# A change to a kernel

A Trainium2 kernel in Tile. Each change is traced through the code before it is run; then its result is given, and at the end why.

## The inputs

From the reference program:

~~~python
D_MODEL = 1024
BATCH = 1
SEQ = 256
DEPTH = 2
DEC_BATCH = 8
DEC_SEQ = 4
PAST_LEN = 2048
PAGE_SIZE = 128
N_MIXERS = 2
N_GDN_LAYERS = (DEPTH + 1) // 2
N_SSM_LAYERS = DEPTH // 2
CONV_WIDTH = 4
EPS = 1e-6
GDN_QK_HEADS = 8
GDN_V_HEADS = 16
GDN_HEAD_DIM = 128
GDN_QK_DIM = GDN_QK_HEADS * GDN_HEAD_DIM
GDN_V_DIM = GDN_V_HEADS * GDN_HEAD_DIM
GDN_CONV_DIM = 2 * GDN_QK_DIM + GDN_V_DIM
GDN_PROJ = GDN_CONV_DIM + GDN_V_DIM + 2 * GDN_V_HEADS
GDN_CHUNK = 64
SSM_D_INNER = 2 * D_MODEL
SSM_HEAD_DIM = 64
SSM_HEADS = SSM_D_INNER // SSM_HEAD_DIM
SSM_GROUPS = 4
SSM_STATE = 128
SSM_CONV_DIM = SSM_D_INNER + 2 * SSM_GROUPS * SSM_STATE
SSM_PROJ = SSM_D_INNER + SSM_CONV_DIM + SSM_HEADS
SSM_CHUNK = 64
FFN_HIDDEN = ((-(-8 * D_MODEL // 3) + 255) // 256) * 256
kernel_name = "hybrid_gdn_ssd_adaln_decode_step"
~~~

The reference program's inputs, by name, type and shape:

~~~text
x_prompt: float32 [1, 256, 1024]
x_sample: float32 [8, 4, 1024]
c_prompt: float32 [1, 1024]
c_sample: float32 [8, 1024]
state_gdn: float32 [1, 8, 16, 128, 128]
state_gdn_conv: float32 [1, 8, 3, 4096]
state_ssm: float32 [1, 8, 32, 64, 128]
state_ssm_conv: float32 [1, 8, 3, 3072]
w_mod: float32 [2, 1024, 6144]
b_mod: float32 [2, 6144]
norm_mix: float32 [2, 1024]
norm_ffn: float32 [2, 1024]
norm_final: float32 [1024]
gdn_w_in: float32 [1, 1024, 6176]
gdn_conv_w: float32 [1, 4, 4096]
gdn_a_log: float32 [1, 16]
gdn_dt_bias: float32 [1, 16]
gdn_norm: float32 [1, 128]
gdn_w_out: float32 [1, 2048, 1024]
ssm_w_in: float32 [1, 1024, 5152]
ssm_conv_w: float32 [1, 4, 3072]
ssm_conv_b: float32 [1, 3072]
ssm_a_log: float32 [1, 32]
ssm_dt_bias: float32 [1, 32]
ssm_d: float32 [1, 32]
ssm_norm: float32 [1, 2048]
ssm_w_out: float32 [1, 2048, 1024]
ffn_w_gate_up: float32 [2, 1024, 5632]
ffn_w_down: float32 [2, 2816, 1024]
~~~

## The kernel

This version passes the check below. Parts that the changes do not touch are left out, as marked.

~~~python
from contextlib import ExitStack, contextmanager
import concourse.bass as bass
import concourse.tile as tile
from concourse import mybir
from concourse._compat import with_exitstack
F32 = mybir.dt.float32
F32R = mybir.dt.float32r
I32 = mybir.dt.int32
AF = mybir.ActivationFunctionType
ALU = mybir.AluOpType
ADD, SUB, MUL, MIN, MAX = ALU.add, ALU.subtract, ALU.mult, ALU.min, ALU.max
P = 128
# ... lines 13 to 15 left out
NB = 8
DM = 1024
# ... lines 18 to 20 left out
EPS = 1e-6
@with_exitstack
def tile_hybrid_step(ctx: ExitStack, tc: tile.TileContext, I, O):
    nc = tc.nc
    V, S, G, T, SY = nc.vector, nc.scalar, nc.gpsimd, nc.tensor, nc.sync
    const = ctx.enter_context(tc.tile_pool(name="const", bufs=1))
    wp = ctx.enter_context(tc.tile_pool(name="wp", bufs=1))
    psd = ctx.enter_context(tc.tile_pool(name="psd", bufs=3, space=bass.MemoryType.PSUM))
    psm = ctx.enter_context(tc.tile_pool(name="psm", bufs=2, space=bass.MemoryType.PSUM))
    half = []
    pss = ctx.enter_context(tc.tile_pool(name="pss", bufs=1, space=bass.MemoryType.PSUM))
    dram = ctx.enter_context(tc.tile_pool(name="dram", bufs=1, space=bass.MemoryType.DRAM))
    def pm(shape, name, tag="f"):
        if tag == "m" and half:
            if len(half) == 1:
                half.append(psm.tile([P, 512], F32, tag="m", name=name))
# ... lines 37 to 50 left out
    def mm(out, lhsT, rhs, start=True, stop=True):
        return T.matmul(out, lhsT=lhsT, rhs=rhs, start=start, stop=stop)
    def burst(calls):
        first = calls[0]()
        with tc.issue_after(first.ins), tc.high_priority(offset=4000):
            for c in calls[1:]:
                c()
    def stt(out, a, s, b, o0, o1):
        return V.scalar_tensor_tensor(out=out, in0=a, scalar=s, in1=b, op0=o0, op1=o1)
    def tt(out, a, b, op):
        V.tensor_tensor(out=out, in0=a, in1=b, op=op)
    def ts(out, a, s1, s2, o0, o1=ALU.bypass):
        V.tensor_scalar(out=out, in0=a, scalar1=s1, scalar2=s2, op0=o0, op1=o1)
    def act(out, a, f, bias=0.0, scale=1.0, accum=None):
        if accum is None:
            return S.activation(out=out, in_=a, func=f, bias=bias, scale=scale)
        else:
            return S.activation(out=out, in_=a, func=f, bias=bias, scale=scale, accum_out=accum)
    def cp(out, a):
        S.activation(out=out, in_=a, func=AF.Copy)
# ... lines 71 to 77 left out
    eps = const.tile([P, 1], F32, name="eps")
    def sel(ap, pattern, base, cm, op=ALU.is_ge, fill=0.0):
        G.affine_select(out=ap, in_=ap, pattern=pattern, compare_op=op, fill=fill, base=base,
                        channel_multiplier=cm)
# ... lines 82 to 122 left out
    def mod_steps(l, s, m):
        pmod = pss.tile([P, 256], F32, tag="s", name=f"mod{l}{s}")
        rs_ = []
        for k in range(KD):
            r = spare.pop(0)() if spare else raw_tile(f"wm{l}{s}{k}")
            SY.dma_start(r, I["w_mod"][l, k * P:(k + 1) * P, s * DM:(s + 1) * DM])
            rs_.append(r)
            if k % 2:
                burst([lambda q=q, k=k, r=r_: mm(pmod[32 * q:32 * q + 32, :], csT[:, k, :], r[:, 256 * q:256 * q + 256],
# ... lines 132 to 141 left out
        tt(m.rearrange("p (q h) r -> p h q r", h=2),
           pt.rearrange("p h (q r) -> p h q r", q=4)[:, :, :, 0:9],
           bmodT[:, l, s, :].rearrange("p (q h) -> p h q", h=2).unsqueeze(3).to_broadcast([P, 2, 4, 9]), ADD)
        if s in (1, 4):
            nw = nmix(l) if s == 1 else nffn(l)
            stt(m, m, 1.0, nw.unsqueeze(2).to_broadcast([P, KD, 9]), ADD, MUL)
        yield
    mod = {(l, s): const.tile([P, KD, 9], F32, name=f"modT{l}{s}") for l in range(2) for s in range(6)}
    todo = []
    def queue_mods(l, ss_):
        for s in ss_:
            todo.append(mod_steps(l, s, mod[l, s]))
    done = [0]
    def fill(n=1):
        while n > 0 and todo:
            try:
                next(todo[0])
                n -= 1
                done[0] += 1
            except StopIteration:
                todo.pop(0)
# ... lines 163 to 166 left out
    class Norm:
        def add(self, k):
# ... lines 169 to 174 left out
            if k < KD - 1:
                tt(self.acc, self.acc, sq, ADD)
                if k == 3:
                    act(lnw, self.acc[:, 0:1], AF.Ln, bias=eps)
                return
            self.ss = pm([P, NT], "ss", "f" if half else "m")
            mm(self.ss, ones, self.acc, stop=False)
# ... lines 182 to 189 stand in the diff
            t = sqt("hs")[:, 0:256].rearrange("p (k t) -> p k t", k=KD)
            t4 = t.rearrange("p k (b t) -> p k b t", t=4)
            xs = (x if u is None else u)[:, :, NP_:NT].rearrange("p k (b t) -> p k b t", t=4)
            bc = lambda a: a[:, :, 1:9].unsqueeze(3).to_broadcast([P, KD, NB, 4])
            tt(t4, xs, bc(A), MUL)
            if u is None:
                tt(t, t, r[:, NP_:NT].unsqueeze(1).to_broadcast([P, KD, NS]), MUL)
# ... lines 197 to 199 left out
            for k in range(KD):
# ... lines 201 to 203 left out
                if u is None:
                    v = sqt("hu")[:, 0:NP_]
                    stt(v, x[:, k, 0:NP_], A[:, k, 0:1], r[:, 0:NP_], MUL, MUL)
                    h = act(hh[:, k, 0:NP_], v, AF.Identity, bias=B[:, k, 0:1])
                    last = stt(hl[:, k, 0:NP_], v, B[:, k, 0:1], hh[:, k, 0:NP_].bitcast(F32), ADD, SUB)
                else:
                    v = u[:, k, 0:NP_]
                    ts(v, v, A[:, k, 0:1], B[:, k, 0:1], MUL, ADD)
# ... lines 212 to 216 left out
        def behind(self):
            with tc.issue_after(self.after[0].ins), tc.issue_after(self.after[1].ins), \
                    tc.issue_after(self.mm.ins):
                yield
    def residual(k, ps, gt):
        stt(x[:, k, 0:NP_], ps[:, 0:NP_], gt[:, k, 0:1], x[:, k, 0:NP_], MUL, ADD)
        u = wp.tile([P, NS], F32, tag="ru", name="ru", bufs=2)
        tt(u.rearrange("p (b t) -> p b t", t=4), ps[:, NP_:NT].rearrange("p (b t) -> p b t", t=4),
           gt[:, k, 1:9].unsqueeze(2).to_broadcast([P, NB, 4]), MUL)
        tt(x[:, k, NP_:NT], x[:, k, NP_:NT], u, ADD)
    def chunk_load(W, c0, k0, nk, off=100):
        r = raw_tile("rw")
        n = nk * 256
        SY.dma_start(r[:, :n].rearrange("p (k c) -> p k c", c=256),
# ... lines 231 to 233 left out
        with tc.high_priority(offset=off):
# ... lines 235 to 240 left out
    def dense_chunk(ps, W, c0, k0, nk, kr, xh, xl):
        wh, wl = early.pop((c0, k0), None) or chunk_load(W, c0, k0, nk)
# ... lines 243 to 259 left out
    def weave(*work):
        work = [(w[0], w[1], w[2] if len(w) > 2 else 0) for w in work if w[0] is not None]
        top = max(n for _, n, _ in work)
        done = [0] * len(work)
        for i in range(1, top + 1):
            for w, (g, n, off) in enumerate(work):
                while done[w] * top < i * n:
                    done[w] += 1
                    if off:
                        with tc.high_priority(offset=off):
                            next(g, None)
                    else:
                        next(g, None)
        for g, _, off in work:
            for _ in g:
                pass
    def mix(a, na, b, nb):
        j = 0
        for i in range(na):
            next(a, None)
            yield
            while (j + 1) * na <= (i + 1) * nb:
                next(b, None)
                j += 1
                yield
        yield from a
        yield from b
    def take(g, n):
        for _ in range(n):
            next(g, None)
            yield
    def mods(n):
        for _ in range(n):
            fill(1)
            yield
    def chain_gens(*gens):
        for g in gens:
            yield from g
    def plan(text, kinds):
        gens, n = [], 0
        for w in text.split():
            make, steps = kinds[w[0]]
            gens.append(make(int(w[1:])))
            n += steps or int(w[1:])
        return chain_gens(*gens), n
    def load32(W, c0):
        r = raw_tile("rw32")
        rv = r[:, :KD * 32].rearrange("p (k c) -> p k c", c=32)
        SY.dma_start(rv, W[:, c0:c0 + 32].rearrange("(k p) c -> p k c", p=P))
# ... lines 309 to 317 left out
    def dense32(W, c0, xh, xl):
        ps = psd.tile([P, NT], F32, tag="d", name="pd")
        whv, wlv = early.pop((c0, 32), None) or load32(W, c0)
# ... lines 321 to 324 left out
        return ps
    def masked_blocks(t, src):
        sv = src.rearrange("p q (b t) -> p b q t", t=4)
        G.tensor_copy(t[:, 0:924].rearrange("p (b y) -> p b y", y=132)[:, :, 0:128].rearrange(
# ... lines 329 to 345 stand in the diff
        q = sp.tile([P, n], F32, tag=nm + "q", name="spq")
        p = sp.tile([P, n], F32, tag=nm + "p", name="spp")
        ts(m, y, 0.0, None, MAX)
        stt(e, y, -1.0, y, MUL, MIN)
        act(e, e, AF.Exp)
        ts(q, e, 2.0, None, ADD)
# ... lines 352 to 354 left out
        ts(p, q, 1.0 / 17.0, None, MUL)
        for k in range(7, 0, -1):
            stt(p, p, 1.0 / (2 * k + 1), q, ADD, MUL)
        stt(p, p, 1.0, e, ADD, MUL)
        stt(y, p, 2.0, m, MUL, ADD)
# ... lines 360 to 367 left out
    class Conv:
        def __init__(self, sp, cw, hist_src, nblk, out_p, out_s, bias):
            self.sp, self.cw, self.bias = sp, cw, bias
# ... lines 371 to 373 left out
        def flush(self):
            if self.late is not None:
# ... lines 376 to 381 left out
                for k in range(4):
                    c0 = g * 512 + k * P
                    SY.dma_start(self.out_p[:, c0:c0 + P], ot[32 * k:32 * k + 3])
                    SY.dma_start(self.out_s[:, :, c0:c0 + P].rearrange("b s c -> (b s) c"), ot[32 * k + 3:32 * k + 27])
        def group(self, g):
            sp = self.sp
            ht = hcs[g % 2]
            for k in range(4):
                c0 = g * 512 + k * P
                SY.dma_start(ht[32 * k:32 * k + 24], self.hist_src[:, :, c0:c0 + P].rearrange("b s c -> (b s) c"))
# ... lines 392 to 398 left out
        def block(self, ps, c):
# ... lines 400 to 407 left out
            ev = e[:, 259:315].rearrange("p (b s) -> p b s", s=7)
            G.tensor_copy(ev[:, :, 0:3], hist[:, c % 4, :].rearrange("p (b s) -> p b s", s=3))
            with tc.high_priority(offset=20):
# ... lines 411 to 436 left out
        act(t, z, AF.Tanh, scale=0.5)
# ... lines 438 to 464 left out
    def gdn(gt1, nrm):
# ... lines 466 to 468 left out
        gp = gst.enter_context(tc.tile_pool(name="gp", bufs=1))
        sp = gst.enter_context(tc.tile_pool(name="gsp", bufs=2))
# ... lines 471 to 515 left out
        cumd = dram.tile([16, 256], F32, name="cumd")
# ... lines 517 to 530 left out
        nb = gp.tile([P, 2, 16], F32, name="nb")
# ... lines 532 to 541 left out
        cbs = gp.tile([P, 4, P], F32, name="cbs")
# ... lines 543 to 554 left out
        ss = gp.tile([P, 2, 18], F32, name="ssq")
# ... lines 556 to 568 left out
        for h in range(2):
# ... lines 570 to 574 left out
            ts(em[:, h, :], ec[:, 1, 16:20], mh, None, MUL)
# ... lines 576 to 578 left out
        def sumsq(x, o, src):
            act(junk, src, AF.Square, accum=ss[:, x, o:o + 1])
# ... lines 581 to 604 left out
        def v_pair(j):
# ... lines 606 to 609 left out
            for e in range(2):
                vf.append(sp.tile([P, 256], F32, tag="kf", name="vf"))
# ... lines 612 to 620 left out
        def s0_products(r, km):
            for h in range(2):
                for x_ in range(2):
                    o = 512 * h + 16 * (h if x_ == 0 else 1 - h)
                    G.tensor_copy(
                        km[:, o:o + 528].rearrange("p (b y) -> p b y", y=132)[:, :, 0:128].rearrange(
# ... lines 627 to 640 stand in the diff
            big = lambda tag, name, n=1024: p1.tile([P, n], F32, tag=tag, name=name)
            v32 = lambda a: a.rearrange("p (n i) -> p n i", i=32)
            Kt = [big(f"kt{c}", "Kt", 1056)[:, 0:1024].rearrange("p (h k) -> p h k", h=8) for c in range(2)]
            KA = p1.tile([P, 2, P], F32, name="KA")
            ksr = p1.tile([P, 8, NS], F32, name="ksr")
            D = v32(big("kt2", "D"))
            for b in range(4):
                SY.dma_start(D[32 * b:32 * b + 32], cumq[b].partition_broadcast(32))
            tt(D, D, nb.rearrange("p c h -> p (c h)").unsqueeze(2).to_broadcast([P, 32, 32]), ADD)
            ts(D, D, 0.0, None, MIN)
            eD = act(D, D, AF.Exp)
            with tc.issue_after(eD.ins):
                act(elS, cbs.rearrange("p i (q b t) -> p i q b t", q=4, t=4)[:, :, :, :, 3], AF.Exp)
                for i in range(4):
                    ts(cbs[:, i, :], cbs[:, i, :], nA[:, i:i + 1], 0.0, ADD, MIN)
                act(cbs, cbs, AF.Exp)
            def k_pair(p_):
                ps = []
                yield from dense_g(ps, W, 1024 + p_ * 256, KD, hh, hl)
                kf = []
                for m in range(2):
                    j = 2 * p_ + m
                    kf.append(sp.tile([P, 256], F32, tag="kf", name="kf"))
# ... lines 664 to 670 left out
                    for c in range(2):
                        sumsq(0, 8 * c + 2 * p_ + m, pk[:, c, m, :])
                for c in range(2):
                    cp(Kt[c][:, 2 * p_:2 * p_ + 2, :], pk[:, c])
                yield
            w1, n1 = plan("k0 q0 k1 k3 q1 k2 q2 q3", dict(k=(k_pair, 7), q=(q_pair, 5), z=(z_pair, 5), v=(v_pair, 7)))
            weave((w1, n1 + 1), (mods(8), 12))
            pk = pm([P, 2, P], "pks")
            for r in range(2):
                T.transpose(pk[:, r, :], ksr[:, 4 * r:4 * r + 4, :].rearrange("p q t -> p (q t)"), ident)
                sumsq(0, 16 + r, pk[:, r, :])
            cp(KA, pk)
            ts(ss[:, 0], ss[:, 0], EPS, None, ADD)
            newton_rsqrt(gp, rs, ss[:, 0, :], 18, "n18")
            for c in range(2):
                tt(Kt[c], Kt[c], rs[:, 8 * c:8 * c + 8].unsqueeze(2).to_broadcast([P, 8, P]), MUL)
# ... lines 687 to 692 left out
            tt(KA, KA, rs[:, 16:18].unsqueeze(2).to_broadcast([P, 2, P]), MUL)
# ... lines 694 to 698 left out
            for c in range(2):
                for jg in range(2):
# ... lines 701 to 704 left out
                    for b in range(4):
                        s = slice(32 * b, 32 * b + 32)
                        o = 8 * c + 4 * jg
                        tt(Gd[s, o:o + 4, :], pg[s, :, s], strict32[s].unsqueeze(1).to_broadcast([32, 4, 32]), MUL)
            Dv = D.rearrange("p (n e) i -> p n e i", e=2)
# ... lines 710 to 712 left out
            V.transpose(out=Lt, in_=D.rearrange("p n i -> p i n"))
# ... lines 714 to 716 left out
            for jj in range(31):
# ... lines 718 to 720 left out
                tt(tv, Lt[:, jj + 1:32, jj:jj + 1].to_broadcast([P, n, w]),
                   X[:, jj:jj + 1, 0:w].to_broadcast([P, n, w]), MUL)
# ... lines 723 to 729 left out
            weave((w2, n2), (chain_gens(s0_products(0, kms[0]), s0_products(1, kms[1])), 16))
# ... lines 731 to 734 left out
        ts(ss[:, 1], ss[:, 1], EPS, None, ADD)
        newton_rsqrt(gp, rq, ss[:, 1, :], 18, "n18")
        ts(rq, rq, 128.0 ** -0.5, None, MUL)
# ... lines 738 to 742 left out
        def fac(n):
            return p2.tile([P, 2, 2, P], F32, tag=n, name=n)
        NYs = [p2.tile([P, 2, P], F32, tag=f"NY{i}", name=f"NY{i}", bufs=1) for i in range(2)]
        for t in NYs:
            G.memset(t[:, :, 96:128], 0.0)
        def apply_n(lz, v, tag="f"):
            p = pm([P, 2, P], "pch", tag)
            for e in range(2):
                mm(p[:, e, :], lz[e], v[:, e, :])
            return p
        pres = {}
        def pre(j):
            for b in range(4):
                s = slice(32 * b, 32 * b + 32)
                for t, src in ((yn, Ync), (yd, Ydc)):
                    G.tensor_copy(t[s, :, :, s], src[s].rearrange("p (c h) i -> p c h i", c=2)[:, :, 2 * j:2 * j + 2, :])
            PP, U, Kd = fac("PP"), fac("U"), fac("Kd")
            for e in range(2):
                SY.dma_start(PP[:, :, e, :], cumd[2 * j + e, :].rearrange("(c i) -> c i", c=2).partition_broadcast(P))
            for c in range(2):
                for e in range(2):
                    ts(PP[:, c, e, :], PP[:, c, e, :], nb[:, c, 2 * j + e:2 * j + e + 1], 0.0, ADD, MIN)
            act(PP, PP, AF.Exp)
            pres[j] = (PP, U, Kd)
            for c in range(2):
# ... lines 768 to 773 left out
                gx = lambda x: GM[:, x:x + 1, :].to_broadcast([P, 2, P])
                tt(NN, PP[:, c], gx(0), MUL)
                tt(PP[:, c], PP[:, c], gx(1), MUL)
                pt = pm([P, P], "pkt2", "m")
                T.transpose(pt, kq(c, j, 0), ident)
                for e in range(2):
                    h = 2 * j + e
                    act(Kd[:, c, e, :], pt, AF.Copy, scale=bte[:, c, h:h + 1])
# ... lines 782 to 787 left out
                G.tensor_copy(U[:, c, :, 0:32], yd[:, c, :, 0:32])
                v = yd[:, c]
                for o in (32, 64, 96):
# ... lines 791 to 794 left out
                    tt(U[:, c, :, o:], yd[:, c, :, o:], p[:, :, o:], SUB)
                    v = U[:, c]
                yield
        def scan(j):
            vt, zs = vts.pop(j), zss.pop(j)
            PP, U, Kd = pres.pop(j)
# ... lines 801 to 804 left out
            for c in range(2):
                if c == 1:
# ... lines 807 to 809 left out
                    for e in range(2):
                        stt(vt[:, 1, e, :], pq[:, e, :], hs_(ec, 1, e), vt[:, 1, e, :], MUL, ADD)
                p = two("pe", U[:, c], vt[:, c])
# ... lines 813 to 815 left out
                pS = two("pS", Kd[:, c], ep)
                yield
                Sn = p2.tile([P, 2, P], F32, tag="S", name="Sn")
                if c == 0:
                    cp(Sn, pS)
                else:
                    for e in range(2):
                        stt(Sn[:, e, :], S1[:, e, :], el1[:, 2 * j + e:2 * j + e + 1], pS[:, e, :], MUL, ADD)
                    SY.dma_start(O[2][0, 0, 2 * j:2 * j + 2].rearrange("h k v -> k h v"), Sn)
                    pq2 = pm([P, 2, P], "pq2", "m")
                    mm(pq2, kq(1, j, 1), S1)
                    yield
                    qo = p2.tile([P, 2, P], F32, tag="qo", name="qo", bufs=1)
                    for e in range(2):
                        act(qo[:, e, :], pq2[:, e, :], AF.Copy, scale=hs_(ec, 0, e))
                po = two("po2", PP[:, c], ep)
                yield
                if c == 0:
                    cp(o[:, c], po)
                else:
                    tt(o[:, c], po, qo, ADD)
                for e in range(2):
                    act(junk, o[:, c, e, :], AF.Square, accum=oss[:, c, e:e + 1])
# ... lines 839 to 841 left out
            rsel = lambda a: a[:, j:16:8].unsqueeze(2).to_broadcast([P, 2, 2])
            tt(oss, oss, rsel(rq2), MUL)
            f4 = lambda a: a.rearrange("p a b -> p (a b)")
            ts(f4(oss), f4(oss), 1.0 / P, EPS, MUL, ADD)
            newton_rsqrt(p2, f4(rr), f4(oss), 4, "n4")
            tt(rr, rr, rsel(rq), MUL)
            for c in range(2):
                for e in range(2):
                    ts(o[:, c, e, :], o[:, c, e, :], rr[:, c, e:e + 1], None, MUL)
            yield
            for c in range(2):
# ... lines 853 to 858 left out
                stt(zc, pO, nwg, zc, MUL, MUL)
# ... lines 860 to 865 left out
        def sample(r):
# ... lines 867 to 871 left out
            cb = cbs[:, 2 * r:2 * r + 2, :]
            NN = p2.tile([P, 2, P], F32, tag="NN", name="NNs", bufs=1)
            gx = lambda x: GM[:, x:x + 1, :].to_broadcast([P, 2, P])
# ... lines 875 to 887 left out
            for e in range(2):
                i = 2 * r + e
                stt(R[:, e, :], R[:, e, :], em[:, 0, i:i + 1], Vs[:, e, :], MUL, ADD)
                stt(R[:, e, :], qo[:, e, :], em[:, 1, i:i + 1], R[:, e, :], MUL, ADD)
            for e in range(2):
                act(qo[:, e, :], pq[:, e, :], AF.Copy, scale=ec[:, 0, 16 + 2 * r + e:17 + 2 * r + e])
# ... lines 894 to 900 left out
            t2 = c1("ss")
# ... lines 902 to 911 left out
            ts(oss, oss, rq2[:, 16 + r:17 + r], 1.0 / P, MUL, MUL)
            ts(oss, oss, EPS, None, ADD)
            rr = p2.tile([P, 2], F32, tag="srr", name="srr")
            newton_rsqrt(p2, rr, oss, 2, "n2")
            ts(rr, rr, rq[:, 16 + r:17 + r], None, MUL)
            pO = pm([P, 2, P], "spO")
            for e in range(2):
                ts(qo[:, e, :], qo[:, e, :], rr[:, e:e + 1], None, MUL)
# ... lines 920 to 922 left out
            stt(zv, pO.rearrange("p e t -> p (e t)"), nwg, zv, MUL, MUL)
# ... lines 924 to 933 left out
        class OV:
            def __init__(self, i):
                self.i = i
            def __getitem__(self, k):
                return ogt[k[1] // 2][self.i][:, k[1] % 2, :]
        proj = out_proj(I["gdn_w_out"][0], ((0, 8), (8, 16)), 16, OV(0), OV(1), gt1, nrm)
        run = lambda g: [None for _ in g]
        run(pre(0))
        fk = dict(v=(v_pair, 7), z=(z_pair, 5), m=(mods, 0), s=(sample, 9), p=(lambda n: take(proj, n), 0),
                  o=(lambda n: sample_out(n // 100, range(n // 10 % 10, n % 10)), 1))
        for j, (line, more) in enumerate((
                ("v2 m4 v3", 3),
                ("v4 m1 m3 z4", 6),
                ("m4 s0 v5", -2),
# ... lines 948 to 953 left out
            weave((scan(j), 14), (pre(j + 1) if j < 7 else None, 13), (fl, n + more))
# ... lines 955 to 960 left out
    def hold(nrm, tiles):
        spare.extend(tiles)
        fill(3)
        with tc.issue_after(nrm.mm.ins):
            fill(4)
    def ffn(l, gt2, prev, nrm, late, n_late, n_mods):
# ... lines 967 to 971 left out
        def main():
            for p_ in range(KF // 2):
                pg, pu, gs = [], [], []
                yield from dense_g(pg, W, p_ * 256, KD, hh, hl)
                for m in range(2):
                    t = fp.tile([P, NT], F32, tag="gs", name="gs", bufs=4)
                    act(t, pg[m], AF.Silu)
                    gs.append(t)
# ... lines 980 to 988 left out
        with prev.behind():
            next(work)
        fill(n_mods[0])
        n_mods[1] = n_mods[1] if l == 0 else 96 - done[0]
        weave((main(), 136), (work, n_late), (mods(n_mods[1]), n_mods[1] + n_mods[2]) if n_mods[1] > 0 else (None, 0))
# ... lines 994 to 1001 left out
    def pattern(lp, src, outs, coefs, n, nm, vw=None):
        t = late_tile(lp, nm)
# ... lines 1004 to 1011 left out
    def late_gdn(fst):
        lp = fst.enter_context(tc.tile_pool(name="lateg", bufs=1))
# ... lines 1014 to 1047 left out
        for b in range(NB):
# ... lines 1049 to 1052 left out
            for r in range(2):
                s0 = late_tile(lp, "s0u").bitcast(F32)
# ... lines 1055 to 1067 left out
    def ssm(gt1, nrm):
        W = I["ssm_w_in"][0]
        gst = ExitStack()
        gp = gst.enter_context(tc.tile_pool(name="sp0", bufs=1))
# ... lines 1072 to 1092 left out
        ecA = gp.tile([P, 8], F32, name="ecA")
        sp = gst.enter_context(tc.tile_pool(name="sp1", bufs=2))
        cumd = dram.tile([32, 256], F32, name="scumd")
# ... lines 1096 to 1106 left out
                def tile(shape, dtype=F32, tag=None, name=None):
                    i = 0 if at_[0] + shape[1] <= 768 else 1
                    o = at_[i]
                    at_[i] += shape[1]
                    return room[i][0:shape[0], o:o + shape[1]]
# ... lines 1112 to 1193 left out
        def x_pair(g, h2):
            if h2 == 0:
                xfs[g] = sp.tile([P, 4, NP_], F32, tag="xf", name="xf")
                xts[g] = sp.tile([P, 2, 4, P], F32, tag="xt", name="xt")
            xf, xt = xfs[g], xts[g]
            ps = []
            yield from dense_g(ps, W, 2048 + (4 * g + 2 * h2) * P, KD, hh, hl)
            for m in range(2):
                pp = 2 * h2 + m
                at = cv.block(ps[m], 4 * g + pp)
                cv.silu(at, xf[:, pp, :], xsA[:, pp, g, :])
# ... lines 1205 to 1210 left out
            for c in range(2):
                tt(xt[:, c, 2 * h2:2 * h2 + 2, :].rearrange("p k (e y) -> p (k e) y", e=2),
                   px[:, c].rearrange("p k (e y) -> p (k e) y", e=2),
                   dt[:, c, hs_:hs_ + 4].unsqueeze(2).to_broadcast([P, 4, 64]), MUL)
# ... lines 1215 to 1223 left out
        def prep(g):
            for pp in range(4):
                D = sp.tile([P, 2, 384], F32, tag="sD", name="D", bufs=3)
                h0 = 8 * g + 2 * pp
                SY.dma_start(D[:, :, 0:NP_], cumd[h0:h0 + 2, :].partition_broadcast(P))
                for e in range(2):
                    h, d = h0 + e, D[:, e, :]
                    for i, c, b_ in ((2, 1, cum[:, 1, h:h + 1]), (0, 0, cum[:, 0, h:h + 1]), (1, 1, c01[:, h:h + 1])):
                        act(d[:, i * P:(i + 1) * P], d[:, c * P:(c + 1) * P], AF.Relu, bias=b_, scale=-1.0)
                    yield
                act(D, D, AF.Exp, scale=-1.0)
                Ds[g, pp] = D
                yield
        def core(g, pt="m"):
            xf, xt = xfs.pop(g), xts.pop(g)
# ... lines 1239 to 1243 left out
            tt(CBm[:, 0:3:2, :], pcb[:, 0:3:2, :], triU.unsqueeze(1).to_broadcast([P, 2, P]), MUL)
            V.tensor_copy(CBm[:, 1, :], pcb[:, 1, :])
            for pp in range(4):
# ... lines 1247 to 1258 stand in the diff
                tt(xf[:, pp, :], xf[:, pp, :], zfs[g, pp // 2][:, pp % 2, :], MUL)
                if pp == 0:
                    sq = sp.tile([P, NP_], F32, tag="sqa", name="sqa", bufs=1)
                    act(sq, xf[:, pp, :], AF.Square)
                else:
                    s1 = sqt("ssq")[:, 0:NP_]
                    act(s1, xf[:, pp, :], AF.Square)
# ... lines 1266 to 1270 left out
            xv = xt.rearrange("p c k (e y) -> p c (k e) y", e=2)
            for c in range(2):
                tt(xv[:, c], xv[:, c], te[:, c, 8 * g:8 * g + 8].unsqueeze(2).to_broadcast([P, 8, 64]), MUL)
            r = group_rstd(pn, 2)
            pst = pm([P, 4, P], "pst", pt)
            for pp in range(4):
                for c in range(2):
                    mm(pst[:, pp, :], xt[:, c, pp, :], Bt[:, c, g, :], start=(c == 0), stop=(c == 1))
# ... lines 1279 to 1281 left out
            SY.dma_start(O[4][0, 0, 8 * g:8 * g + 8].rearrange("(k e) p n -> (e p) k n", e=2), so)
            for pp in range(4):
                blk = 4 * g + pp
                stt(xf[:, pp, :], xf[:, pp, :], nwssm[:, blk:blk + 1], r, MUL, MUL)
                cp(yh[:, blk, 0:NP_], xf[:, pp, :])
                tt(yl[:, blk, 0:NP_], xf[:, pp, :], yh[:, blk, 0:NP_].bitcast(F32), SUB)
                yield
        pyo = []
        def s0_products():
# ... lines 1291 to 1293 left out
            pyo.append(pss.tile([P, 512], F32, tag="s", name="pyo"))
            for b in range(NB):
                hs = []
                for h2 in range(2):
                    h0 = raw_tile("h0")
                    SY.dma_start(h0.rearrange("p (k n) -> p k n", k=8),
                                 I["state_ssm"][0, b, 16 * h2:16 * h2 + 16].rearrange("(k e) p n -> (e p) k n", e=2))
                    for gi in range(2):
                        s = slice(512 * gi, 512 * gi + 512)
# ... lines 1303 to 1307 left out
                        hs.append(h0[:, s])
                        yield
                burst([lambda g=g: mm(pyo[0][32 * g:32 * g + 32, :], kms[:, b * P + 32 * g:b * P + 32 * g + 32], hs[g],
                                      start=(b == 0), stop=(b == NB - 1)) for g in (3, 0, 1, 2)])
                yield
        kg = lambda a: a.rearrange("p (g k) -> p k g", k=4).unsqueeze(3).to_broadcast([P, 4, 4, NS])
        scb_ = []
        def sample_decays():
            cbs = sp.tile([P, 1024], F32, tag="skms", name="scbs", bufs=1).rearrange("p (i t) -> p i t", i=8)
            scb_.append(cbs)
            SY.dma_start(cbs, cumsd[:].partition_broadcast(P))
            yield
            for i in range(8):
                ts(cbs[:, i, :], cbs[:, i, :], cumA[:, i:i + 1], 0.0, SUB, MIN)
            act(cbs, cbs, AF.Exp)
            yield
        def sample():
            cbs = scb_[0]
            pcb = pm([P, P], "apcb")
            mm(pcb, f2(BCs[:, 0]), f2(BCs[:, 1]))
            CBA = sp.tile([P, P], F32, tag="CBA", name="CBA", bufs=1)
            tt(CBA, pcb, mS[:, 1, :], MUL)
            for i in range(8):
                stt(cbs[:, i, :], cbs[:, i, :], dtA[:, i:i + 1], CBA, MUL, MUL)
            pxa = pm([P, 4, P], "pxa")
            for pp in range(4):
                T.transpose(pxa[:, pp, :], f2(xsA[:, pp]), ident)
            xtA = sp.tile([P, 512], F32, tag="hT", name="xtA")
            cp(xtA, f2(pxa))
            yield
            py = pm([P, 512], "apy")
            for i in range(8):
                mm(py[:, 64 * i:64 * i + 64], cbs[:, i, :], xtA[:, 64 * i:64 * i + 64])
            yield
            yA = sp.tile([P, 512], F32, tag="hT", name="yA")
            tt(yA.rearrange("p (h y) -> p h y", h=8), pyo[0].rearrange("p (h y) -> p h y", h=8),
               ecA.unsqueeze(2).to_broadcast([P, 8, 64]), MUL)
            tt(yA, yA, py, ADD)
            pyT = pm([P, 4, P], "pyT")
            for pp in range(4):
                T.transpose(pyT[:, pp, :], yA[:, pp * P:(pp + 1) * P], ident)
            yield
            y1 = sp.tile([P, 4, 4, NS], F32, tag="so", name="y1s", bufs=1)
            tt(y1, xsA, kg(Dp), MUL)
            tt(f3(y1), f3(y1), f2(pyT), ADD)
            yield
            sq = sp.tile([P, 4, P], F32, tag="hT", name="sqs")
# ... lines 1355 to 1357 left out
            for g0, g1 in ((0, 3), (3, 4)):
                gs, cs = slice(g0, g1), slice(32 * g0, 32 * g1)
# ... lines 1360 to 1362 left out
                for pp in range(4):
                    mm(pn[:, 0:1], sq[:, pp, :], ones[:, 0:1], start=(pp == 0), stop=(pp == 3))
# ... lines 1365 to 1367 left out
                tt(y1k[:, :, cs], y1k[:, :, cs], r[:, cs].unsqueeze(1).to_broadcast([P, 4, 32 * (g1 - g0)]), MUL)
                cp(yv(yh)[:, :, gs], y1[:, :, gs])
                tt(yv(yl)[:, :, gs], y1[:, :, gs], yv(yh)[:, :, gs].bitcast(F32), SUB)
                yield
        s0 = s0_products()
        seq = chain_gens
        fill(1)
        weave((decays(), 6), (seq(*[bc_pair(p_) for p_ in range(4)]), 29), (mods(4), 18))
        smp_ = sample()
        proj = out_proj(I["ssm_w_out"][0], ((0, 12), (12, 16)), 16, yh, yl, gt1, nrm)
        kinds = dict(x=(lambda n: x_pair(n // 10, n % 10), 7), z=(lambda n: z_pair(n // 10, n % 10), 5), m=(mods, 0),
                     s=(lambda n: take(s0, n), 0), D=(lambda n: sample_decays(), 2), S=(lambda n: take(smp_, n), 0),
                     p=(lambda n: take(proj, n), 0),
                     Z=(lambda n: mix(z_pair(n // 100, n // 10 % 10), 5, take(smp_, n % 10), n % 10), 11))
        for g, (line, more, side, smore, nc_, np_, tag) in enumerate((
                ("z01 z00 x00 x01", 3, "m4", 8, 0, 8, "m"),
                ("z11 x10 x11 z10", 5, "s28", 2, 13, 23, "f"),
                ("x20 x21 z21 z20", 0, "s13 D2", 4, 16, 7, "m"),
                ("x30 x31 Z306 z31 S5", 0, "", 0, 17, 9, "m"),
                ("p24", 0, "m8", 12, 15, 0, "f"))):
            main, n = plan(line, kinds)
            side, m = plan(side, kinds)
            weave((core(g - 1, tag) if g else None, nc_), (main, n + more),
                  (prep(g) if g < 4 else None, np_), (side if m else None, m + smore))
        cv.flush()
# ... lines 1393 to 1398 left out
        hold(nrm, [lambda: f2(sp.tile([P, 4, NP_], F32, tag="xf", name="wmx"))] * 2 +
             [lambda: flat(sp.tile([P, 2, 4, P], F32, tag="xt", name="wmt"))] * 2)
        gst.close()
    def late_ssm(fst):
        lp = fst.enter_context(tc.tile_pool(name="lates", bufs=1))
        bB = late_tile(lp, "bB")[:, 0:512].bitcast(F32).rearrange("p (j x) -> p j x", j=4)
        G.tensor_copy(bB.rearrange("p j (b s t) -> p (j b) s t", s=4, t=4),
                      BCs[:, 0].rearrange("p q (b t) -> p (q b) t", t=4).unsqueeze(2).to_broadcast([P, 32, 4, 4]))
# ... lines 1407 to 1414 left out
        for g in range(4):
# ... lines 1416 to 1424 left out
            tt(xw, px, dtwB[:, 8 * g:8 * g + 8].unsqueeze(2).to_broadcast([P, 8, 64]), MUL)
            pattern(lp, xw.rearrange("p a b -> p (a b)"), [XB[:, g, :]], [(cD, pat[:, 1:2])], 512, "lx")
        yield
        for bq in range(4):
            for h2 in range(2):
                hv, Bz = [], []
                for g in (2 * h2, 2 * h2 + 1):
                    t = lp.tile([P, 2 * P], F32R, tag="Bz", name="Bz", bufs=3)
                    act(t, BB[:, g].rearrange("p v n -> p (v n)").bitcast(F32), AF.Copy, scale=mB[:, bq:bq + 1])
                    Bz.append(t)
                for v in range(2):
                    t = late_tile(lp, "h0u").bitcast(F32).rearrange("p (k n) -> p k n", k=8)
                    SY.dma_start(t, I["state_ssm"][0, 2 * bq + v, 16 * h2:16 * h2 + 16].rearrange(
                        "(k e) p n -> (e p) k n", e=2))
                    hv.append(t)
                for k2 in range(4):
                    pu = pm([P, 2, 2, P], "lsu")
                    for i in range(2):
                        k = 2 * k2 + i
                        g, pp = 2 * h2 + k // 4, k % 4
                        mm(pu[:, i].rearrange("p v n -> p (v n)"), XB[:, g, pp * P:(pp + 1) * P], Bz[k // 4])
                    for i in range(2):
                        k = 2 * k2 + i
                        g, pp = 2 * h2 + k // 4, k % 4
                        for v in range(2):
                            o = 8 * g + 2 * bq + v
                            stt(hv[v][:, k, :], hv[v][:, k, :], elP[:, pp, o:o + 1], pu[:, i, v, :], MUL, ADD)
# ... lines 1452 to 1552 left out
    fin = ctx.enter_context(tc.tile_pool(name="fin", bufs=1))
    class Final:
        def __init__(self):
# ... lines 1556 to 1558 left out
            self.ss = fin.tile([P, 3, 6], F32, name="fss")
# ... lines 1560 to 1596 left out
def kernel(**inputs):
# ... lines 1598 to 1608 left out
    for i, shape in enumerate(_OUTS):
        O.append(nc.dram_tensor(f"out_{i}_dram", shape, _mybir.dt.float32, kind="ExternalOutput").ap())
# ... lines 1611 to 1614 left out
~~~

## The check

Each version is built for the chip and then run in the instruction-level simulator with its race detector on. The run must end, and the outputs must be finite and agree with the reference within bounds. A version can fail by a data race, a semaphore race, a deadlock, NaN or inf, wrong values, a read of memory that it has not written, or a refusal by the build. The simulator fills memory that was never written with NaN and refuses most reads of bytes that still belong to an earlier tile. Tile gives a tile its slot at its first write; tiles of one tag take their slots in the order in which the code first writes them, while other ready work may be reordered; a deadlock over slots is found when the kernel is built. The race detector takes semaphore waits and drains, with what follows from them, as order. Queue order serves between TensorE's matmuls and transposes, except in the row-tile case below; on another engine it does not order a compute instruction's write after an earlier compute instruction's read, whatever the distance. It also counts as data races, when nothing orders them, two engines on one PSUM bank and 32-partition quadrant, reads included; two matmuls from different row tiles of one tiling mode into one bank and quadrant; and two Pool instructions in which different Q7 cores both read or both write the same 16 partitions, the cores being counted from each operand's start partition. A wait on an engine's compute instruction covers its earlier compute instructions. Most reads of SBUF or PSUM bytes last written under another tensor's name are refused, padding included.

## Change 1, to the kernel above

~~~diff
--- before.py
+++ after.py
@@ -182,8 +182,8 @@
             self.mm = mm(self.ss, ones, sq, start=False)
         def rstd(self):
             r = wp.tile([P, NT], F32, tag="rs", name="rs", bufs=1)
-            act(r, self.ss, AF.Ln, bias=eps, scale=1.0 / DM)
-            act(r, r, AF.Exp, scale=-0.5)
+            ts(r, self.ss, 1.0 / DM, EPS, MUL, ADD)
+            G.tensor_scalar(out=r, in0=r, scalar1=0.0, scalar2=-0.5, op0=ADD, op1=ALU.pow)
             return r
         def apply(self, A, B, u=None, W=None, c0=0, at=()):
             r = None if u is not None else self.rstd()
@@ -329,17 +329,7 @@
             "p b (q t) -> p b q t", q=4)[:, :, :, 0:4], sv[:, 0:7])
         G.tensor_copy(t[:, 896:1024].rearrange("p (q t) -> p q t", q=4)[:, :, 28:32], sv[:, 7])
     def newton_rsqrt(sp, out, a, n, nm):
-        y = sp.tile([P, n], F32, tag=nm + "y", name="ny")
-        u = sp.tile([P, n], F32, tag=nm + "u", name="nu")
-        ts(y.bitcast(I32), a.bitcast(I32), -0.5, 1597463007.0, MUL, ADD)
-        tt(u, y, y, MUL)
-        stt(u, u, -0.5, a, MUL, MUL)
-        stt(y, u, 1.5, y, ADD, MUL)
-        tt(u, y, y, MUL)
-        tt(u, u, a, MUL)
-        ts(y, y, 0.375, None, MUL)
-        stt(u, u, -10.0 / 3.0, u, ADD, MUL)
-        stt(out, u, 5.0, y, ADD, MUL)
+        G.tensor_scalar(out=out, in0=a, scalar1=0.0, scalar2=-0.5, op0=ADD, op1=ALU.pow)
     def softplus(sp, y, n, nm):
         m = sp.tile([P, n], F32, tag=nm + "m", name="spm")
         e = sp.tile([P, n], F32, tag=nm + "e", name="spe")
@@ -627,14 +617,16 @@
                             "p b (q t) -> p b q t", q=4)[:, :, :, 0:4],
                         kqs[:, r, x_, :, 16 * h:16 * h + 16].rearrange("p q (b t) -> p b q t", t=4))
             pa = pss.tile([P, 2, 256], F32, tag="s", name="spa")
+            ss_ = []
             for b in range(NB):
                 s0 = raw_tile("s0")
                 SY.dma_start(s0.rearrange("p (h v) -> p h v", h=8),
                              I["state_gdn"][0, b, 8 * r:8 * r + 8].rearrange("h k v -> k h v"))
-                for q in range(4):
-                    mm(pa[32 * q:32 * q + 32, b // 4, :],
-                       km[:, b * P + 32 * q:b * P + 32 * q + 32], s0[:, 256 * q:256 * q + 256],
-                       start=(b == 0), stop=(b == NB - 1))
+                ss_.append(s0)
+                if b % 2:
+                    burst([lambda q=q, b=b_: mm(pa[32 * q:32 * q + 32, b // 4, :], km[:, b * P + 32 * q:b * P + 32 * q + 32],
+                                                ss_[b][:, 256 * q:256 * q + 256], start=(b == 1), stop=(b == NB - 2))
+                           for b_ in (b, b - 1) for q in range(4)])
                 yield
             cp(KSQ[:, r].rearrange("p x e v -> p x (e v)"), pa)
         with tc.tile_pool(name="gp1", bufs=1) as p1:
@@ -1247,12 +1239,9 @@
                 D = Ds.pop((g, pp))
                 tt(D, D, f2(CBm).unsqueeze(1).to_broadcast([P, 2, 384]), MUL)
                 py = pm([P, NP_], "py", pt)
-                for e in range(2):
-                    s = slice(64 * e, 64 * e + 64)
-                    mm(py[s, :], xt[:, 0, pp, s], D[:, e, 0:256], stop=False)
-                for e in range(2):
-                    s = slice(64 * e, 64 * e + 64)
-                    mm(py[s, P:], xt[:, 1, pp, s], D[:, e, 256:384], start=False)
+                ev = lambda e: slice(64 * e, 64 * e + 64)
+                burst([lambda e=e: mm(py[ev(e), :], xt[:, 0, pp, ev(e)], D[:, e, 0:256], stop=False) for e in range(2)] +
+                      [lambda e=e: mm(py[ev(e), P:], xt[:, 1, pp, ev(e)], D[:, e, 256:384], start=False) for e in range(2)])
                 yield
                 blk = 4 * g + pp
                 stt(xf[:, pp, :], xf[:, pp, :], Dp[:, blk:blk + 1], py, MUL, ADD)
~~~

### Trace

1. Inventory, in diff order.
 - `Norm.rstd`: two ScalarE activations on `r` (pool `wp`, tag "rs", one slot) become a VectorE `ts` from PSUM `self.ss`, then an in-place GpSimd `tensor_scalar` with add and pow.
 - `newton_rsqrt`: nine VectorE operations and tiles `ny`, `nu` become one GpSimd `tensor_scalar` from `a` to `out`.
 - gdn `s0_products`: list `ss_` holds the `s0` raw tiles. Matmuls into `pa` (pss, tag "s") are issued every second trip as a burst of eight, `b` before `b - 1`, with new start and stop conditions.
 - ssm `core`: four matmuls into `py` become one burst; local names `s` and the loop `e` go, and `ev` arrives.

2. `rstd`, operands. `ts(r, self.ss, 1.0 / DM, EPS, MUL, ADD)` has one PSUM input on VectorE and an fp32 SBUF output, which the engine may do. The GpSimd instruction reads and writes only `r`, allocated from `wp`, an SBUF pool. The Trainium skill's ban on PSUM for GpSimd is therefore respected. Its scalars are immediates, 0.0 and -0.5. The Trainium skill does not say which ALU operations GpSimd accepts, so legality of pow there rests on no printed line; this stays as residual risk.

3. `rstd`, values. Before: exp(-0.5·ln(ss/DM + eps)). After: (ss/DM + EPS + 0)^-0.5, the same function. `self.ss` is a ones-matrix product of squares, covering all `NT` columns by `mm(self.ss, ones, self.acc, stop=False)` and its partner, so every base is at least 1e-6 up to rounding. No NaN arises from a negative base.

4. `rstd`, order. Is the Pool write of `r` ordered after the V write, and the later V reads in `apply` after Pool? All go through tile `r`, so Tile emits a wait for each cross-engine pair. The next use of the one "rs" slot is a fresh tile whose first write waits for the release of all accessors. Both operands of the Pool instruction start at partition 0, hence each core touches its own 16 partitions. The removed ScalarE activations carried only waits on the same tile, and the `eps` tile is still read by the `lnw` activation. Nothing dangles.

5. `newton_rsqrt`, operands at the printed calls: `ss[:, 0, :]` and `ss[:, 1, :]` come from `gp.tile([P, 2, 18]`, SBUF; `oss` is passed as four columns and two columns, with `ts` having just written it in place. `rr` at the sample is `p2.tile([P, 2]`. The allocations of `rs`, `rq` and the scan `oss`, `rr` are left out; the old body used them as SBUF-compatible operands, but so would it have accepted one PSUM operand. `rr` and `oss` are scalars for VectorE and accumulator outputs of ScalarE, and no printed matmul writes either. `a` is not modified, as before. No printed caller uses `y` or `u` outside.

6. `newton_rsqrt`, values. Does each base stay positive and written? Columns 0 to 15 of `ss[:, 0]` come from `sumsq(0, 8 * c + 2 * p_ + m, ...)` for c in 0..1, p_ in 0..3, m in 0..1: all sixteen; 16 and 17 come from the `pks` loop. EPS is added first. The old routine approximated the same a^-0.5, so the new values are only closer. The VectorE readers such as `tt(Kt[c], Kt[c], rs[...]...)` follow through tile tracking, now across Pool and DVE with a semaphore.

7. gdn `s0_products`, run by hand. b=0: load, append, no matmul, yield. b=1: the comprehension gives b_=1 with q=0..3, then b_=0 with q=0..3. Defaults `q=q, b=b_` bind each value, and `ss_[1]`, `ss_[0]` both exist. Calls 1 to 4 have `start=(b == 1)` true; calls 5 to 8 false. Trip b=3: 3 then 2, no start. Trip b=5: 5 then 4, index `b // 4` is 1. Trip b=7: 7 then 6, stop true on b=6, the last issued. Every b is used once.

8. Accumulation bits. `pa` is 2 × 256 × 4 = 2048 bytes, one bank. b=1, q clears the bits of quadrant q over the whole bank and sets columns 0–255; b=0 then adds. b=5 meets clear bits in columns 256–511 and overwrites; b=4, 7, 6 add. If b=0 ran before b=1 in a quadrant, its sum would be lost. Could high priority reorder them? Both write the same bytes `pa[32q.., 0, :]`, a write-after-write dependency, and `burst` makes calls 2–8 follow call 1. Between b=1 and b=5 in a quadrant two bursts of same-bank writes stand, and the b=3, b=2 matmuls overlap b=1. For b=5 against b=1 the bytes are disjoint; Tile's tracking is at bank level within a tensor, giving queue order. The earlier b=4 against b=0 had the same geometry.

9. Row tiles and collisions. Each stationary slice `km[:, ...32 columns]` spans all 128 partitions, so there is one row tile and four column tiles. MATMULs complete in program order. The reader `cp(KSQ...)` is on ScalarE after the generator's last burst and depends on all `pa` writes.

10. Slots. Does holding two `s0` tiles form a cycle? At b=0 one raw tile waits for the burst; b=1 needs a second while `w2` loads others. Those others are freed by their own consumers, independent of `s0`. Of the two `s0` loads, the first burst call waits on the b=1 load only. A cycle needs too few raw buffers; the definition of `raw_tile` is left out. `mod_steps` (`if k % 2: burst`) and the ssm `s0_products` (two `h0` per `hs`) already keep two, so at least two slots must exist on those paths, although the combined load with this weave is not countable here.

11. Generator count: still one yield per b, eight per `r`, so `weave(..., 16)` is consumed as before. The `pa` slot is taken by call 1, at ordinary priority; the high-priority calls allocate nothing, so tag order is unaffected.

12. `core`. Burst order: e=0 full, e=1 full, e=0 `P:`, e=1 `P:`, the former order exactly. `ev(0)` is 0:64, `ev(1)` 64:128; start defaults to true for the first two, clearing quadrants 0–1 and 2–3 separately; the last two accumulate in columns 128–255, already written. D slices 0:256 and 256:384 match 256 and 128 output columns. `pp`, `D`, `xt`, `py` are read at call time, within the same trip, before the yield. Readers `stt(xf..., py, ...)` follow by tracking. Whether an omitted line of `core` uses the old `s` cannot be seen; the printed remainder does not.

13. Weighing. The riskiest new access is the b=0 matmul adding onto b=1's bits; `start=(b == 1)` with b first in `(b, b - 1)` closes it. Remaining doubts are pow on GpSimd and the raw slot count, neither shown to fail by any printed line. The forecast is that the version will pass.

Verdict before the run: it passes the check (chance of passing: 77 in 100).

### Result

The version was refused by the build.

~~~text
AssertionError: tensor_scalar on nc.gpsimd: op0=add and op1=pow must each be one of bypass, add, subtract, mult, max, min, is_equal, is_gt, is_ge, is_le, is_lt, the Pool engine's TENSOR_SCALAR op set (neuron-cc: NCC_IXCG966 "Instruction engine check failed (Pool)"; a bit-vector op pair is a Vector-engine-only form there, NCC_IBIR766). not_equal and the bit-vector ops run on nc.vector.tensor_scalar; divide, pow, mod and abs_max on neither engine's tensor_scalar
  line 1601, in kernel: tile_hybrid_step(tc, I, O)
  line 1479, in tile_hybrid_step: r = nrm.rstd()
  line 186, in rstd: G.tensor_scalar(out=r, in0=r, scalar1=0.0, scalar2=-0.5, op0=ADD, op1=ALU.pow)
~~~

## Trying a fix

The build refuses `tensor_scalar` on `nc.gpsimd` with op0=add and op1=pow: pow is outside the Pool set the message lists, and the message denies it to VectorE's `tensor_scalar` too. The traceback reaches line 186 in `rstd`, called from line 1479. Step 2 left this legality open as a risk. Change 1 wrote `ALU.pow` there, and again in `newton_rsqrt`, where the same refusal would follow. A repair has to supply a^-0.5 without pow in `tensor_scalar`, so moving the instruction to VectorE would not do. ScalarE's `Ln` followed by `Exp` with scale -0.5 gives it, as the old `rstd` did. That keeps the new `ts` in `rstd`, leaves `newton_rsqrt` short, without `y` and `u`, and off VectorE, and touches neither burst edit.

~~~diff
--- before.py
+++ after.py
@@ -184,5 +184,6 @@
             r = wp.tile([P, NT], F32, tag="rs", name="rs", bufs=1)
             ts(r, self.ss, 1.0 / DM, EPS, MUL, ADD)
-            G.tensor_scalar(out=r, in0=r, scalar1=0.0, scalar2=-0.5, op0=ADD, op1=ALU.pow)
+            act(r, r, AF.Ln)
+            act(r, r, AF.Exp, scale=-0.5)
             return r
         def apply(self, A, B, u=None, W=None, c0=0, at=()):
@@ -330,5 +331,6 @@
         G.tensor_copy(t[:, 896:1024].rearrange("p (q t) -> p q t", q=4)[:, :, 28:32], sv[:, 7])
     def newton_rsqrt(sp, out, a, n, nm):
-        G.tensor_scalar(out=out, in0=a, scalar1=0.0, scalar2=-0.5, op0=ADD, op1=ALU.pow)
+        act(out, a, AF.Ln)
+        act(out, out, AF.Exp, scale=-0.5)
     def softplus(sp, y, n, nm):
         m = sp.tile([P, n], F32, tag=nm + "m", name="spm")
~~~

Both pow instructions are gone, and `Ln` and `Exp` are already built by this kernel. The printed bases carry EPS before `Ln`, so no logarithm of zero arises, and no tile is added. New risk: `newton_rsqrt` now depends on ScalarE's accuracy, and left-out callers are unseen. The refusal may also have hidden a slot deadlock from the paired `s0` tiles, or a left-out use of `s` in `core`. These weigh less than the direct cure. Chance of passing: 77 in 100.

The patched version passed the check.

The pass confirms that no refused pair remains and that `Ln` then `Exp` meets the bounds in both helpers, with the burst edits in place; nothing was run on a chip. No hunk was tested alone. The patch cures the fault. It gives up the Pool placement that the change wanted: ScalarE does two activations per inverse square root in both helpers, which in `rstd` is what it did before the change, now with the VectorE `ts` in front. The parameters `sp`, `n` and `nm` of `newton_rsqrt` are left unused.

## Why change 1 failed

The rule comes from the build's message: each operation of a Pool `tensor_scalar` must be in that engine's own set. A legal first operation does not excuse the second, and operand memories and immediates do not enter into it. Before the change, `rstd` used activation functions on ScalarE and `newton_rsqrt` used only multiplies and adds on VectorE, so neither line asked `tensor_scalar` for a power.

The trace in hindsight. Step 2 stopped too early. It checked the memories and the immediate scalars of the new Pool instruction, then wrote that "legality of pow there rests on no printed line; this stays as residual risk". Step 13 turned that doubt into a pass because it was not "shown to fail". It also ranked the b=0 matmul as the riskiest new access, when the new operation was the one that the build refused. Step 5 checked where the `newton_rsqrt` operands live and never its operation pair. Two side remarks are also false, without bearing on the refusal. Step 4 says that the removed activations carried only waits on the tile `r`, but the first of them also read `self.ss` and `eps`; the new `ts` reads `self.ss` and takes over that wait. Step 8 says that two bursts stand between b=1 and b=5, but only the b=0 half of the first burst and the one burst of b=3 and b=2 do.

The printed code gave a warning, though not the list itself. The kernel names its arithmetic operations as `ADD, SUB, MUL, MIN, MAX`, its printed lines use no `ALU.pow`, and the two inverse square root routines shown are built from Ln and Exp or from nine VectorE instructions. The engine table of the Trainium skill's page "Trainium Architecture — The Big Picture" also lists transcendentals such as exp and sqrt as not for VectorE; it does not settle Pool, but it shows that engines differ in what they compute. Two new uses of a power operation deserved more weight than a chance of 77 allowed.

The values that steps 3 and 6 predict for the pow instructions were never produced, since that version was not built. The patched version computes the same function by other instructions. Its pass agrees with steps 7 to 12 on the burst edits, which it keeps unchanged.

To carry over. When a change gives `tensor_scalar` an operation that the kernel has not used on that engine, check both `op0` and `op1` against the operation set before tracing values or order. Per the message, pow is allowed on neither Pool nor VectorE `tensor_scalar`.
